# A change to a kernel

A Trainium2 kernel in raw Bass. Each change is traced through the code before it is run; then its result is given, and at the end why.

## The inputs

From the reference program:

~~~python
D_MODEL = 1024
BATCH = 1
SEQ = 256
DEPTH = 2
HEAD_DIM = 64
EPS = 1e-6
MLA_HEADS = 8
MLA_NOPE = 64
MLA_ROPE = 32
MLA_V = 64
Q_LORA = 384
KV_LORA = 256
ROPE_THETA = 10000.0
Q_BLOCK = 128
DIL_HEADS = 8
DIL_PATTERNS = ((128, 1), (512, 4), (2048, 16))
DIL_BLOCK = max(w // d for (w, d) in DIL_PATTERNS)
MOBA_HEADS = 16
MOBA_BLOCK = 256
MOBA_TOPK = 3
MOBA_QCHUNK = 16
D_FF = 4 * D_MODEL
PLE_DIM = 256
N_EVEN = (DEPTH + 1) // 2
N_ODD = DEPTH // 2
EVEN_IN = Q_LORA + KV_LORA + MLA_ROPE + 3 * DIL_HEADS * HEAD_DIM
EVEN_MIX = MLA_HEADS * MLA_V + DIL_HEADS * HEAD_DIM
ODD_MIX = MOBA_HEADS * HEAD_DIM
GRID_W = 64
CTX_LEN = 256
CONV_W = 1024
CONV_K = 3
N_HEADS = 8
N_KV_HEADS = 2
HEAD_DIM_2 = 128
GROUP = N_HEADS // N_KV_HEADS
ROPE_AXIS_DIM = HEAD_DIM_2 // 2
ROPE_PAIRS = ROPE_AXIS_DIM // 2
ATTN_SCALE = HEAD_DIM_2 ** -0.5
GLA_HEADS = 4
GLA_DK = D_MODEL // 2
GLA_DV = D_MODEL
GLA_DKH = GLA_DK // GLA_HEADS
GLA_DVH = GLA_DV // GLA_HEADS
GLA_RANK = 16
def setup_inputs(seed=0):
    out = dict(first_inputs(seed))
    for name, value in second_inputs(seed + 1).items():
        if name != "x":
            out[name + "_2"] = value
    return out
def setup_inputs(seed=0):
    import zlib
    import numpy as np
    out = dict(_drawn_inputs(seed))
    spreads = {}
    factors = {'e_cq_norm': 8.0,
     'e_ckv_norm': 5.026,
     'e_qn_nope': 8.0,
     'e_qn_rope': 8.0,
     'e_kn_nope': 8.0,
     'e_kn_rope': 8.0,
     'e_dil_qn': 5.114,
     'e_dil_kn': 5.759,
     'o_qn': 7.651,
     'o_kn': 5.922,
     'ple_norm': 6.004,
     'g_pre_2': 3.747,
     'g_post_2': 7.265,
     'q_norm_g_2': 200.0,
     'k_norm_g_2': 200.0,
     'b_decay_fwd_2': 64.0,
     'b_decay_bwd_2': 64.0,
     'gla_norm_g_2': 200.0,
     'b_gate_2': 8.0}
    for name, (base, spread) in spreads.items():
        noise = np.random.default_rng([zlib.crc32(name.encode()), seed]).standard_normal(out[name].shape)
        drawn = base * np.exp(spread * noise) if base else spread * noise
        out[name] = jnp.asarray(drawn.astype(out[name].dtype))
    for name, factor in factors.items():
        out[name] = (out[name] * factor).astype(out[name].dtype)
    return out
~~~

## The kernel

This version passes the check below. Parts that the changes do not touch are left out, as marked.

~~~python
from contextlib import ExitStack
import concourse.bass as bass
from concourse import mybir
F32 = mybir.dt.float32
F32R = mybir.dt.float32r
I32 = mybir.dt.int32
ALU = mybir.AluOpType
ACT = mybir.ActivationFunctionType
AX = mybir.AxisListType.X
P = 128
D = 1024
KC = D // P
S = 256
NT = S // P
EPS = 1e-6
RSQRT_SEED = float(0x5F3759DF)
BLK = 512
# ... lines 18 to 21 left out
ADA_W = 3 * D // (2 * FF_STEPS)
# ... lines 23 to 25 left out
Q_LORA, KV_LORA, ROPE, NOPE, HD = 384, 256, 32, 64, 64
# ... lines 27 to 31 left out
MLA_D = NOPE + ROPE
# ... lines 33 to 37 left out
        self.base, self.i = {}, 0
    def now(self, sem):
        return self.base.get(sem.name, 0)
    def next(self, sem, n=1):
        self.base[sem.name] = self.base.get(sem.name, 0) + n
        return self.base[sem.name]
# ... lines 44 to 62 left out
    def std(w, row=lambda i: 0, col=lambda i: 0):
# ... lines 64 to 78 left out
    for layer in range(2):
# ... lines 80 to 96 left out
GH, GDK, GDV, RANK = 4, 128, 256, 16
# ... lines 98 to 105 left out
TT = TOK // P
LEVELS = [P >> (n + 1) for n in range(7)]
TILES = {0: [2, 3, 0, 1], 1: [3, 2, 1, 0]}
# ... lines 109 to 113 left out
def second_plan(io):
# ... lines 115 to 122 left out
    for layer in range(2):
        w, n = io["w_in_2"][layer], layer
        def gated(name, b, br):
            return (f"{name}{n}", 1, [std(w, C_MG + b * D + half * BLK) for half in range(2)] + [std(br, half * BLK) for half in range(2)])
# ... lines 127 to 140 left out
def mixer_kernel(nc, io, out):
    plan = weight_plan(io) + second_plan(io)
    quads = [(name, sizes(q)) for name, _, qs in plan for q in qs]
    with ExitStack() as ctx:
        def sb(name, shape, dt=F32):
            return ctx.enter_context(nc.sbuf_tensor(name, shape, dt))
        def sem(name):
            return ctx.enter_context(nc.semaphore(name))
# ... lines 149 to 151 left out
        ATH = sb("ATH", [P, KC, 2 * S], F32R)
        ATL = sb("ATL", [P, KC, 2 * S], F32R)
# ... lines 154 to 158 left out
        bank = [ctx.enter_context(nc.psum_tensor(f"bank{b}", [P, BLK], F32)) for b in range(8)]
# ... lines 160 to 163 left out
        ident = cst("ident")
# ... lines 165 to 176 left out
        QKT = view(2 * 2 * S).rearrange("p (b n) -> p b n", b=2)
# ... lines 178 to 216 left out
        SPARE = sb("SPARE", [P, BLK])
        MOD = sb("MOD", [P, 2, 3 * KC, 2])
# ... lines 219 to 224 left out
        cond_sig, ada_used, ada_acc, ada_sums = (sem(n) for n in ("cond_sig", "ada_used", "ada_acc", "ada_sums"))
# ... lines 226 to 231 left out
        bank_free = [sem(f"bank_free{b}") for b in range(8)]
# ... lines 233 to 243 left out
        gated = sem("gated")
        zeroed = sem("zeroed")
        stored = sem("stored")
        BTH = sb("BTH", [P, KC, TOK], F32R)
        BTL = sb("BTL", [P, KC, TOK], F32R)
        TABLES = [[SPACE[:, 0:2 * KEYS], ARENA[:, a:a + 2 * KEYS]] for a in (NT * EVEN_IN + 4 * NT * MLA_D, NT * 3 * ODD_W + 4 * NT * MLA_D)]
        EBL = sb("EBL", [P, 2, TT])
        TMPA = sb("TMPA", [P, 1])[:, :]
        one = cst("ones")[:, 0:1]
        def at(base, n, pattern=None, **kw):
# ... lines 254 to 259 left out
        GBC = at(14848, 2 * D, "p (v n) -> p v n", v=2)
# ... lines 261 to 274 left out
        STATE = at(16384, 6 * GDV, "p (d s v) -> p d s v", d=2, s=3)
# ... lines 276 to 286 left out
        G = [at(base, 4 * TOK, "p (c n) -> p c n", c=4) for base in (10240, 4096)]
# ... lines 288 to 316 left out
        ada_taken, x_ss, x_diag, x_turned, x_val, x_new = (sem(n) for n in ("ada_taken", "x_ss", "x_diag", "x_turned", "x_val", "x_new"))
        o_done, o_squared, g_bc, g_bcast = (sem(n) for n in ("o_done", "o_squared", "g_bc", "g_bcast"))
        sig_done, bt_ready, inputs_ready, z_read = sem("sig_done"), sem("bt_ready"), sem("inputs_ready"), sem("z_read")
        tri_in, tri_ready = sem("tri_in"), sem("tri_ready")
        g_pre, g_logs, g_la, g_qb, g_kc, g_diff, g_exp = (sem(n) for n in ("g_pre", "g_logs", "g_la", "g_qb", "g_kc", "g_diff", "g_exp"))
        g_keys, g_kturned, g_kready, g_pair, g_level = (sem(n) for n in ("g_keys", "g_kturned", "g_kready", "g_pair", "g_level"))
        g_min, g_abs, g_normed, piece_out, z_out = (sem(n) for n in ("g_min", "g_abs", "g_normed", "piece_out", "z_out"))
        g_outer, g_state, g_att, g_out, g_rows, g_turned = (sem(n) for n in ("g_outer", "g_state", "g_att", "g_out", "g_rows", "g_turned"))
# ... lines 325 to 330 stand in the diff
            T = Tally()
            def load_modulation(layer, i, k):
                row, column = k % SLOTS * 2 * P, i * 2 * ADA_W + k // SLOTS * ADA_W
                src = io["w_ada_2"][layer][row:row + 2 * P, bass.ds(column, ADA_W)].rearrange("(c p) n -> p c n", p=P)
                sp.wait_ge(ada_used, T.next(ada_used))
                sp.dma_start(ADA[k % ADA_BUFS].rearrange("p (c n) -> p c n", c=2), src).then_inc(ada_landed[k % ADA_BUFS], 16)
            def load_table(layer, i):
                at = (T_DIL, T_MOBA)[layer] + 2 * i * KEYS
                if i >= 2:
                    sp.wait_ge(max_ready, layer * 2 * HEADS_E + 2 * (i - 1))
                elif layer:
                    sp.wait_ge(ada_sums, 1)
                sp.dma_start(TABLES[layer][i % 2], io["tables"][:, at:at + 2 * KEYS]).then_inc(table_in[i % 2], 16)
            def load_quads(qs, i, modulation=None, tables={}):
                for n, quad in enumerate(qs):
                    for slot, (w, row, column, k, width) in enumerate(quad):
                        for table in tables.get(n * SLOTS + slot, ()):
                            load_table(*table)
                        src = w[bass.ds(row(i), k * P), bass.ds(column(i), width)].rearrange("(c p) n -> p c n", p=P)
                        sp.wait_ge(lo_split, T.next(lo_split))
                        sp.dma_start(RAW[:, slot, 0:k * width].rearrange("p (c n) -> p c n", c=k), src) \
                            .then_inc(raw_landed[slot], 16)
                        if modulation is not None and n * SLOTS + slot in ADA_AFTER:
                            load_modulation(modulation, i, ADA_AFTER.index(n * SLOTS + slot))
# ... lines 355 to 361 stand in the diff
                elif name == "ukv":
                    load_quads(qs, 0, tables={3: [(0, 1)]})
# ... lines 364 to 371 left out
                else:
                    modulation = int(name[-1]) if name in ("ff0", "ff1") else None
# ... lines 374 to 377 left out
            for t in range(NT):
                sp.wait_ge(out_rows, t + 1)
                sp.dma_start(out[0][t * P:(t + 1) * P, :], h[:, t, :]).then_inc(stored, 16)
            sp.wait_ge(stored, 16 * NT)
        @block.gpsimd
        def _(pool):
            T = Tally()
            nc.gpsimd.memset(ZERO[:, :], 0.0).then_inc(zeroed, 1)
            def gla(layer):
                tq = TOK if layer == 0 else S
                steps = 4 + (len(LEVELS) - 1) * (tq // S) + 1
                for i in range(GH):
# ... lines 390 to 392 left out
                    nc.gpsimd.tensor_tensor(K2X, k, k, ALU.add).then_inc(g_kc, 1)
# ... lines 394 to 397 left out
                    nc.gpsimd.tensor_tensor(P1[:, 1, :, 0:tq], P1[:, 1, :, 0:tq], q, ALU.mult).then_inc(g_qb, 1)
# ... lines 399 to 402 left out
        def _(act):
# ... lines 404 to 410 left out
            def hi_unit(slot, k, width):
                act.wait_ge(raw_landed[slot], T.next(raw_landed[slot], 16))
                n = k * width
                nc.scalar.activation(WHI[:, slot, 0:n], RAW[:, slot, 0:n], ACT.Copy).then_inc(hi_split, 1)
            order = [q for _, q in quads] + [None]
            def segment(name, groups, work=lambda j, base: None, after={}):
                at = [n for n, _ in quads].index(name)
                n, qs = next((n, qs) for s, n, qs in plan if s == name)
                own = [q for q in quads if q[0] == name]
                nothing = lambda base: None
                def step(i, j, nxt):
                    base = T.now(gemm_step)
                    after.get((i, j, -1), nothing)(base)
                    for slot, (k, width) in enumerate(nxt or []):
                        if slot == SLOTS - 1:
                            work(j, base)
                        act.wait_ge(gemm_step, base + (slot + 1) * groups[j])
                        hi_unit(slot, k, width)
                        after.get((i, j, slot), nothing)(base)
                    if nxt is None:
                        work(j, base)
                    T.next(gemm_step, SLOTS * groups[j])
                for i in range(n):
                    T.i = i
                    for j in range(len(own)):
                        step(i, j, order[at] if j + 1 == len(own) and i + 1 < n else order[at + j + 1])
            def chunks_out(src, dst, gains=None):
                act.wait_ge(turned, T.next(turned))
                if gains is None:
                    nc.scalar.activation(dst, src[:, :].rearrange("p (c n) -> p c n", c=2), ACT.Copy).then_inc(chunk_val, 1)
# ... lines 441 to 456 left out
            def heads(pairs):
                def operands(i):
                    d, kind = pairs[i]
                    for par in range(2) if d == MLA_D else (i % 2,):
                        act.wait_ge(qk_turned, T.next(qk_turned))
                        nc.scalar.activation(QKT[0:d, par, 0:S], bank[par][0:d, 0:S], ACT.Copy)
                        nc.scalar.activation(QKT[0:d, par, S:2 * S], bank[par][0:d, S:2 * S], ACT.Copy,
                                             scale=GQK[0:d, kind:kind + 1]).then_inc(qk_ready, 1)
# ... lines 465 to 467 left out
                nc.scalar.activation(PIN.rearrange("p t n -> p (t n)"), bank[7][:, :], ACT.Copy).then_inc(p_val, 1)
# ... lines 469 to 598 left out
            for layer in range(2):
# ... lines 600 to 639 left out
                def gla_pair(i, p, *which):
                    if p:
                        act.wait_ge(g_level, (layer * GH + i) * (1 + len(LEVELS)) + 2 * p + 1)
                    for t in which:
                        if t >= nq:
                            continue
                        act.wait_ge(g_diff, T.next(g_diff))
                        for l in range(2):
                            dst, src = P2[:, l, t, :, :].rearrange("p k n -> p (k n)"), bank[t % 2][:, l * 2 * P:(l + 1) * 2 * P]
                            half = LEVELS[2 * p + l]
                            last = nc.scalar.activation(dst.rearrange("p (m e x) -> p m e x", e=2, x=half),
                                                        src.rearrange("p (e m x) -> p m e x", e=2, x=half), ACT.Exp)
                        last.then_inc(g_exp, 1)
# ... lines 653 to 657 left out
                def taken(q, u):
# ... lines 659 to 666 left out
                    nc.scalar.activation(dst, src, ACT.Copy, scale=scale).then_inc(piece_out, 1)
# ... lines 668 to 716 left out
                def sigmoid_g(b, rooms=G):
                    def work(j, base):
                        if j == 1 and b == 2:
                            act.wait_ge(z_read, layer + 1)
                        if j < 2 and b == 1:
                            act.wait_ge(bt_ready, layer * 10 + 3 + j)
                        if j < 2:
                            for c in range(4):
                                act.wait_ge(gemm_step, base + 4 * (SLOTS - 1) + c + 1)
                                nc.scalar.activation(rooms[j][:, c, 0:tq], bank[c][:, 0:tq], ACT.Sigmoid,
                                                     bias=col("b_gate_2", (layer * 3 + b) * KC + j * 4 + c)).then_inc(bank_free[c], 1)
                        if j == 1 and b == 1 and layer == 0:
                            act.wait_ge(inputs_ready, 2)
                            load_decay(1)
                            act.dma_start(MASK, io["mask"]).then_inc(mask_in, 16)
                    return work
                segment(f"mgc{layer}", [4] * 4, sigmoid_g(2, GC))
                def square_heads(room, count, w):
                    def work(j, base):
                        block = j
                        for c in range(count):
                            act.wait_ge(gemm_step, base + count * (SLOTS - 1) + c + 1)
                            nc.scalar.activation(room[:, bass.ds(block * 4 * TOK + c * TOK, w)], bank[c][:, 0:w], ACT.Square).then_inc(a_sq, 1)
# ... lines 740 to 762 left out
                def gate_taken(u):
                    act.wait_ge(gemm_step, steps1 + u + 1)
                    nc.scalar.activation(ZA[u][:, 0:tq], bank[7][:, 0:tq], ACT.Copy).then_inc(z_out, 1)
# ... lines 766 to 778 left out
                segment(f"mgb{layer}", [4] * 4, sigmoid_g(1, GA))
                def conv_z(j, base):
# ... lines 781 to 797 stand in the diff
                        o_square(v, t, 1)
                    if layer == 0:
# ... lines 800 to 806 left out
                def out_work(j, base):
                    if j == 0:
                        for n in range(nq):
                            act.wait_ge(gemm_step, base + nq * (SLOTS - 1) + n + 1)
                            o_square(n // 2, n % 2, 0)
# ... lines 812 to 818 stand in the diff
        @block.vector
        def _(dve):
# ... lines 821 to 824 left out
            weights = iter([(slot, k * width) for _, n, qs in plan for _ in range(n) for q in qs for slot, (k, width) in enumerate(sizes(q))])
            def lo(count, between=lambda: None):
                for _ in range(count):
                    slot, n = next(weights, (None, 0))
                    if n:
                        dve.wait_ge(hi_split, T.next(hi_split))
                        V.tensor_tensor(WLO[:, slot, 0:n], RAW[:, slot, 0:n], WHI[:, slot, 0:n], ALU.subtract).then_inc(lo_split, 1)
                    between()
# ... lines 833 to 858 left out
            def rows_out(dst, base, units, banks, width=BLK, scaled_by=None, squared=False):
                for t in range(NT):
# ... lines 861 to 868 left out
                    last.then_inc(bank_free[banks + t], 1)
                    T.next(bank_free[banks + t])
            def add_rows(base, units, cols, banks):
                for t in range(NT):
                    block_done(base, 0, units, t)
                    last = V.tensor_tensor(h[:, t, cols], h[:, t, cols], bank[banks + t][:, :], ALU.add)
                    last.then_inc(bank_free[banks + t], 1)
# ... lines 876 to 1159 left out
            for layer in range(2):
# ... lines 1161 to 1178 left out
                def modulation(i, k, c):
                    if c == 0:
                        dve.wait_ge(ada_landed[k % ADA_BUFS], T.next(ada_landed[k % ADA_BUFS], 16))
                    n = 2 * (k % SLOTS) + c
                    w = ADA[k % ADA_BUFS][:, c * ADA_W:(c + 1) * ADA_W]
                    for v in range(2):
                        a, s = ACC[v][:, bass.ds(i * 2 * ADA_W + k // SLOTS * ADA_W, ADA_W)], CTMP[:, 2 * n + v:2 * n + v + 1]
                        last = V.tensor_scalar(a, w, s, None, ALU.mult) if n == 0 else \
                            V.scalar_tensor_tensor(a, w, s, a, ALU.mult, ALU.add)
                    if c:
                        last.then_inc(ada_used, 1)
                    drain()
# ... lines 1191 to 1242 left out
                dve.wait_ge(ada_sums, T.next(ada_sums))
# ... lines 1244 to 1246 left out
                V.tensor_tensor(MOD[:, layer, late:3 * KC, :], bank[0][:, 0:2 * MOD_STEP].rearrange("p (c v) -> p c v", v=2),
                                b_ada[:, late:3 * KC, :].to_broadcast([P, MOD_STEP, 2]), ALU.add).then_inc(bank_free[0], 1)
# ... lines 1249 to 1258 left out
                for b in range(2):
# ... lines 1260 to 1268 left out
                    for t in range(NT):
                        n = 2 * (1 - b) + t
                        dve.wait_ge(bank_free[n], T.next(bank_free[n]) + 1)
# ... lines 1272 to 1297 left out
            def freed(ins, c):
                ins.then_inc(bank_free[c], 1)
                T.next(bank_free[c])
            for layer in range(2):
                tq = TOK if layer == 0 else S
                nq = tq // P
                sides = ((0, slice(0, S)), (1, slice(S, TOK)))
# ... lines 1305 to 1323 left out
                orders = [TILES[d] for d in range(2)]
# ... lines 1325 to 1361 left out
                def gla_place(m):
                    drain()
                    dve.wait_ge(g_level, T.next(g_level))
                    V.memset(TMPA, 0.0)
                    mask = MASK[:, m * P:(m + 1) * P].rearrange("p (o n) -> p o n", o=1).to_broadcast([P, nq, P])
# ... lines 1367 to 1382 stand in the diff
                    last.then_inc(g_state, 1)
                def gla_squares():
                    dve.wait_ge(g_out, T.next(g_out))
                    o = [bank[6 + t // 2][:, t % 2 * GDV:(t % 2 + 1) * GDV] for t in range(nq)]
# ... lines 1387 to 1396 left out
                def gla_rows():
                    o = [bank[6 + t // 2][:, t % 2 * GDV:(t % 2 + 1) * GDV] for t in range(nq)]
                    for t in range(nq):
                        last = V.tensor_scalar(ON[:, t, :], o[t], GR[:, t:t + 1], None, ALU.mult)
                    last.then_inc(g_rows, 1)
                def gla_gains(i):
                    for c in range(2):
                        dve.wait_ge(g_turned, T.next(g_turned))
                        last = V.tensor_scalar(VG[:, 0:nq, bass.ds(i * GDV + c * P, P)], bank[6 + c][:, 0:tq].rearrange("p (t n) -> p t n", t=nq),
                                               col("gla_norm_g_2", layer * 2 + c), None, ALU.mult)
                    last.then_inc(g_normed, 1)
                    drain()
                gla_min(6)
# ... lines 1410 to 1421 stand in the diff
                    gla_place(2)
                    gla_level(2, i)
# ... lines 1424 to 1446 left out
                gla_place(2)
                gla_level(2, GH - 1)
# ... lines 1449 to 1455 stand in the diff
                gla_place(5)
# ... lines 1457 to 1462 stand in the diff
                lo(1)
                gla_gains(GH - 1)
# ... lines 1465 to 1499 left out
                def gated(first, then=lambda n: None, rooms=G, gate=None):
                    def branch(n, c):
                        dve.wait_ge(bank_free[c], T.now(bank_free[c]) + 1)
                        y, o, g = Y[:, n * 4 + c, 0:tq], bank[c][:, 0:tq], rooms[n][:, c, 0:tq]
                        if first:
                            freed(V.tensor_tensor(y, g, o, ALU.mult), c)
                        else:
                            freed(V.tensor_tensor(WG[:, 0:tq], g, o, ALU.mult), c)
                            drain()
                            V.tensor_tensor(y, y, WG[:, 0:tq], ALU.add)
                            drain()
                    for n in range(2):
                        for c in range(4):
                            T.next(bank_free[c])
                        T.next(gemm_step, 4 * SLOTS)
                        if gate:
                            gate(n)
                        else:
                            lo(SLOTS)
                    for n in range(2):
                        groups(n, branch)
                        then(n)
                    drain()
# ... lines 1523 to 1528 left out
                def rotate(r):
# ... lines 1530 to 1533 left out
                    V.tensor_tensor(QS[:, r, 0:S], QS[:, r, 0:S], ROTW[:, r, :], ALU.add).then_inc(a_q, 1)
# ... lines 1535 to 1584 left out
                for c in range(TT):
                    dve.wait_ge(gemm_step, base + TT * (SLOTS - 1) + c + 1)
# ... lines 1587 to 1656 left out
                def weigh(v, t, half):
                    dve.wait_ge(o_squared, T.next(o_squared))
                    n, at = 4 * half + 2 * v + t, slice(half * BLK, (half + 1) * BLK)
                    V.tensor_tensor(OTMP[v][:, t, at], bank[n][:, :], GBC[:, v, at], ALU.mult).then_inc(bank_free[n], 1)
                    T.next(bank_free[n])
                def post(v):
                    V.tensor_tensor(OS, OSS[:, v, :, 0], OSS[:, v, :, 1], ALU.add)
                    drain()
                    V.tensor_scalar(OS, OS, EPS, None, ALU.add)
                    drain()
                    rsqrt(ORS, OS, nt1[:, 0:NT])
                    for t in range(NT):
                        V.scalar_tensor_tensor(rows[v][:, t, :], OTMP[v][:, t, :], ORS[:, t:t + 1], rows[v][:, t, :], ALU.mult, ALU.add) \
# ... lines 1670 to 1675 stand in the diff
                    weigh(1, 0, 1)
                    weigh(1, 1, 1)
# ... lines 1678 to 1696 left out
        def _(pe):
            T = Tally()
            mm, turn = nc.tensor.matmul, nc.tensor.transpose
# ... lines 1700 to 1705 left out
            def unit(slot, ready=None):
                pe.wait_ge(lo_split, T.next(lo_split) + SLOTS)
                if ready is not None:
                    pe.wait_ge(*ready)
            def rows_unit(slot, k, width, b0, c0, first, last, a, tok, acc, ready):
                unit(slot, ready)
                for t in range(NT):
                    if first and not acc:
                        pe.wait_ge(bank_free[b0 + t], T.next(bank_free[b0 + t]))
# ... lines 1715 to 1720 left out
            def rows_block(units, width, b0, chunk0=0, tok=0, ready=None, acc=False, a=(ATH, ATL), after={}):
                c0 = chunk0
                for u, (slot, k) in enumerate(units):
                    rows_unit(slot, k, width, b0, c0, u == 0, u == len(units) - 1, a, tok, acc, ready and ready[u])
                    c0 += k
                    if u in after:
                        after[u]()
# ... lines 1728 to 1735 left out
            def cols_block(ready=None, tok=0, width=S, after={}):
                for slot in range(SLOTS):
                    unit(slot, ready and ready[slot])
                    for j in range(BLK // P):
                        if slot == 0:
                            pe.wait_ge(bank_free[j], T.next(bank_free[j]))
# ... lines 1742 to 1749 left out
            std_units = [(s, 2) for s in range(SLOTS)]
# ... lines 1751 to 1769 left out
            def heads(pairs, stages, order):
                def operands(i):
                    room = stages[i % 2]
# ... lines 1773 to 1787 left out
                ready = next_ready()
                ready = [ready[1], ready[1], ready[2], ready[3]]
                for par in range(2):
                    pe.wait_ge(bank_free[par], T.now(bank_free[par]) + 1)
# ... lines 1792 to 1798 left out
                for par in range(2, 4):
                    pe.wait_ge(bank_free[par], T.now(bank_free[par]) + 1)
                for i in range(n + 1):
                    if i == n:
                        T.next(max_ready, 2)
                    if i < n:
                        apart = pairs[i][0] == MLA_D
                        for par in range(2):
# ... lines 1807 to 1810 left out
                            room = QKT[0:MLA_D, par, :] if apart else QKT[par * HD:(par + 1) * HD, i % 2, :]
                            q, k = room[:, 0:S], room[:, S:2 * S]
                            mm(bank[2 + par][:, 0:P], q[:, 0:P], k[:, 0:P], start=True, stop=True)
                            mm(bank[2 + par][:, P:KEYS], q[:, P:S], k, start=True, stop=True).then_inc(scored, 1)
# ... lines 1815 to 1824 left out
                    if i > 0:
# ... lines 1826 to 1828 left out
                        for par in range(2):
# ... lines 1830 to 1835 left out
                            mm(o[:, HD:2 * HD], p[:, 2 * P:KEYS], value(1, e + par), start=False, stop=True).then_inc(head_out, 1)
# ... lines 1837 to 1842 left out
            ready = next_ready()
# ... lines 1844 to 1847 left out
            for layer in range(2):
                if layer == 0:
# ... lines 1850 to 1854 left out
                    ready = next_ready()
# ... lines 1856 to 1864 left out
                    ready, turn_last = heads(dil + mla, [STAGE0, STAGE1[0]], (2, 3, 0, 1))
                else:
# ... lines 1867 to 1870 left out
                    ready, turn_last = heads(moba, [STAGE0, STAGE1[1]], (0, 1, 2, 3))
# ... lines 1872 to 1883 left out
                for i in range(FF_STEPS):
# ... lines 1885 to 1890 left out
                    for j in range(2):
                        ending = i == FF_STEPS - 1
                        if ending and j == 1:
                            ready = next_ready()
                        rows_block(std_units, BLK, 4 + 2 * j, tok=S, ready=hidden, acc=True, after={1: turn_first} if ending and j else {})
                        if ending:
                            for b in range(4 + 2 * j, 6 + 2 * j):
                                mm(bank[b][:, :], ZERO[0:1, 0:P], ZERO[0:1, :], start=False, stop=True, skip_group_check=True) \
                                    .then_inc(acc_open, 1)
                def modulation(v):
                    for n in range(MOD_STEP):
                        at = ((FF_STEPS - 1) * MOD_STEP + n) * P
                        last = mm(bank[0][:, 2 * n + v:2 * n + v + 1], ACC[v][:, at:at + P], cst("ones")[:, 0:1], start=True, stop=True)
                    return last
# ... lines 1905 to 1915 stand in the diff
                        if b < 4:
                            pe.wait_ge(bank_free[b], T.now(bank_free[b]) + 1)
                    for g in range(KC // 2):
                        for c in range(2 * g, 2 * g + 2):
                            for t in range(NT):
                                o = (c % 2) * S + t * P
                                last = mm(bank[XBANKS[v][g]][:, o:o + P], rows[v][:, t, c * P:(c + 1) * P], DIAGX[:, v, t, :], start=True, stop=True)
                        last.then_inc(x_turned, 1)
# ... lines 1924 to 1930 stand in the diff
            def cols_product(groups, rhs, width, b0=0, ready=None, wcols=BLK, after={}):
                rh, rl = rhs
                for slot in range(SLOTS):
                    unit(slot, ready and ready[slot])
                    for j in range(groups):
                        if slot == 0:
                            pe.wait_ge(bank_free[j], T.next(bank_free[j]))
                        for c in range(2):
                            w = slice(c * wcols + j * P, c * wcols + (j + 1) * P)
                            last = product(bank[j][:, 0:width], WHI[:, slot, w], WLO[:, slot, w], rh[:, 2 * slot + c, 0:width],
                                           rl[:, 2 * slot + c, 0:width], slot == 0 and c == 0, slot == SLOTS - 1 and c == 1)
                        last.then_inc(gemm_step, 1)
                    after.get(slot, lambda: None)()
            def rows_product(width, ready=None, after={}):
                for slot in range(SLOTS):
                    unit(slot, ready and ready[slot])
                    for t in range(TT):
                        if slot == 0:
                            pe.wait_ge(bank_free[t], T.next(bank_free[t]))
# ... lines 1950 to 1959 left out
            def keys_product(context, latent):
                pe.wait_ge(x_val, T.next(x_val, KC) - KC // 2)
                for slot in range(SLOTS):
                    unit(slot, context[slot])
                    for j, b in enumerate(XBANKS[1]):
                        if slot == 0:
                            pe.wait_ge(bank_free[b], T.next(bank_free[b]))
# ... lines 1967 to 1971 left out
                for slot in range(SLOTS):
                    pe.wait_ge(*latent[slot])
                    for j, b in enumerate(XBANKS[1]):
                        for c in range(2):
                            w = slice(c * BLK + j * P, c * BLK + (j + 1) * P)
# ... lines 1977 to 1991 stand in the diff
                    for t in range(nq):
                        if slot == 0:
                            pe.wait_ge(bank_free[t], T.next(bank_free[t]))
                        for c in range(2):
                            w, tk = slice(c * BLK, (c + 1) * BLK), slice(t * P, (t + 1) * P)
# ... lines 1997 to 2004 stand in the diff
                    for slot in range(SLOTS):
                        if t == tiles[0]:
# ... lines 2007 to 2016 left out
            for layer in range(2):
                tq = TOK if layer == 0 else S
                nq = tq // P
                AT, BT = (ATH, ATL), (BTH, BTL)
# ... lines 2021 to 2072 left out
                def gla_pair(i, p, *which):
                    for t in which:
                        if t >= nq:
                            continue
                        exps_done(i, 4 + p * nq + t - 1)
                        for d in range(2):
                            at0 = TRI_LEVEL + (2 * p + d) * 2 * P
                            columns = TRI[:, at0:at0 + 2 * P].rearrange("p (l k n) -> p l k n", l=2, k=2)
                            whole, first, apart = bank[t % 2][:, :], P // 2 * (1 - d), P // 2 * (1 + 2 * d)
                            o = bass.AP(whole.tensor, whole.offset + first, [list(whole.ap[0]), [2 * P, 2], [apart, 2], [1, P // 2]])
                            last = gla_sums(i, o, d, t, columns)
                        last.then_inc(g_diff, 1)
# ... lines 2085 to 2109 left out
                def gla_turn():
                    pe.wait_ge(g_keys, T.next(g_keys))
                    for d in range(2):
                        for t in range(TT):
                            last = turn(bank[4 + d][:, t * P:(t + 1) * P], P1[:, 0, d, t * P:(t + 1) * P], ident)
                    last.then_inc(g_kturned, 1)
                o = [bank[6 + t // 2][:, t % 2 * GDV:(t % 2 + 1) * GDV] for t in range(nq)]
                def values(i):
                    return [VG[:, t, bass.ds(i * GDV, GDV)] for t in range(TT)]
                def gla_outer(i):
# ... lines 2120 to 2130 stand in the diff
                        pe.wait_ge(g_normed, T.next(g_normed))
                    opened = set()
                    for n in range(1, TT):
                        pe.wait_ge(g_state, T.next(g_state))
                        for d in range(2):
                            t = TILES[d][n]
# ... lines 2137 to 2145 left out
                def gla_rows():
                    pe.wait_ge(g_rows, T.next(g_rows))
                    for c in range(2):
                        for t in range(nq):
                            last = turn(bank[6 + c][:, t * P:(t + 1) * P], ON[:, t, c * P:(c + 1) * P], ident)
                        last.then_inc(g_turned, 1)
                for b in (2, 3):
                    pe.wait_ge(bank_free[b], T.now(bank_free[b]) + 1)
# ... lines 2154 to 2164 left out
                gla_pair(0, 0, 0, 1)
                gla_turn()
                gla_pair(0, 0, 2, 3)
                columns(0, 3, 0)
# ... lines 2169 to 2177 stand in the diff
                    gla_scores(2, i)
                    pe.wait_ge(g_min, 2 * (layer * GH + i + 2))
                    pe.wait_ge(g_abs, 2 * (layer * GH + i + 2))
                    columns(i + 1, 0, 0)
                    gla_pair(i, 1, 2, 3)
# ... lines 2183 to 2200 left out
                    gla_pair(i + 1, 0, 2, 3)
                    value_tile(i + 1, 3)
                    gla_rows()
                    columns(i + 1, 3, 0)
# ... lines 2205 to 2213 stand in the diff
                gla_pair(i, 1, 2, 3)
                columns(GH, 0, 1)
                gla_scores(3, i)
                gla_pair(i, 2, 0, 1)
# ... lines 2218 to 2225 left out
                gla_scores(7, i)
                columns(GH, 2, 1)
# ... lines 2228 to 2246 stand in the diff
                    mm(o, cst("rot"), q, start=True, stop=True).then_inc(a_rot, 1)
                def key_sums():
                    pe.wait_ge(a_sq, T.next(a_sq, AKV))
                    for n in range(AKV * TT):
                        last = mm(bank[4][:, AH * nq + n:AH * nq + n + 1], SQK[:, n * P:(n + 1) * P], one_col, start=True, stop=True)
# ... lines 2252 to 2336 left out
                gate_unit(7, 1)
                gated(branch_ready())
# ... lines 2339 to 2345 stand in the diff
                    turn_x(1)
INV_TURN = float(1.0 / (2.0 * 3.141592653589793))
# ... lines 2348 to 2383 left out
    half = ROPE // 2
# ... lines 2385 to 2439 left out
~~~

## The check

Each version is built for the chip and then run in the instruction-level simulator with its race detector on. The run must end, and the outputs must be finite and agree with the reference within bounds. A version can fail by a data race, a semaphore race, a deadlock, NaN or inf, wrong values, a read of memory that it has not written, or a refusal by the build. The simulator fills memory that was never written with NaN and refuses most reads of bytes that still belong to an earlier tile. The race detector takes semaphore waits and drains, with what follows from them, as order. Queue order serves between TensorE's matmuls and transposes, except in the row-tile case below; on another engine it does not order a compute instruction's write after an earlier compute instruction's read, whatever the distance. It also counts as data races, when nothing orders them, two engines on one PSUM bank and 32-partition quadrant, reads included; two matmuls from different row tiles of one tiling mode into one bank and quadrant; and two Pool instructions in which different Q7 cores both read or both write the same 16 partitions, the cores being counted from each operand's start partition. A wait on an engine's compute instruction covers its earlier compute instructions. Most reads of SBUF or PSUM bytes last written under another tensor's name are refused, padding included.

## Change 1, to the kernel above

~~~diff
--- before.py
+++ after.py
@@ -325,6 +325,9 @@
         a_sq, a_sums, a_stored, a_diag, a_bc, a_gain, a_rot, a_q, a_score = (sem(n) for n in ("a_sq", "a_sums", "a_stored", "a_diag", "a_bc", "a_gain", "a_rot", "a_q", "a_score"))
         a_max, a_exp, a_norm, a_turned, a_pt, a_out = (sem(n) for n in ("a_max", "a_exp", "a_norm", "a_turned", "a_pt", "a_out"))
         out_rows = sem("out_rows")
+        g_short, g_rows_out, g_rows_in = sem("g_short"), sem("g_rows_out"), sem("g_rows_in")
+        GROWS = SPARE[0:2 * KC, 0:P]
+        gate_store = nc.dram_tensor("gate_store", (2, KC, 2, P), F32, kind="Internal").ap()
         block = ctx.enter_context(nc.Block())
         @block.sync
         def _(sp):
@@ -355,7 +358,17 @@
             for half in range(2):
                 columns = slice(half * BLK, (half + 1) * BLK)
                 sp.dma_start(h[:, :, columns], io["x"][0][:, columns].rearrange("(t p) n -> p t n", p=P)).then_inc(x_in[half], 16)
+            def load_gate_rows(layer, sides):
+                sp.wait_ge(g_bc, layer + 1)
+                sp.dma_start(gate_store[layer].rearrange("c v n -> (c v) n"), GROWS).then_inc(g_rows_out, 16)
+                sp.wait_ge(bt_ready, layer * 10 + 6)
+                sp.wait_ge(g_rows_out, 16 * (layer + 1))
+                for v in range(sides):
+                    row = gate_store[layer][:, v, :].rearrange("(o c) n -> o c n", o=1).to_broadcast([P, KC, P])
+                    sp.dma_start(GBC[:, v, :].rearrange("p (c n) -> p c n", c=KC), row).then_inc(g_rows_in, 16)
             for name, n, qs in plan:
+                if name in ("out0", "out1"):
+                    load_gate_rows(int(name[-1]), 2 - int(name[-1]))
                 if name == "uq":
                     sp.dma_start(CAUSAL, io["tables"][:, T_CAUSAL:T_CAUSAL + KEYS]).then_inc(causal_in, 16)
                     load_quads(qs, 0, tables={3: [(0, 0)]})
@@ -781,17 +794,16 @@
                     if j == 3:
                         sigmoid_z(SIGC, 1)(j, base)
                 segment(f"conv{layer}", [4] * 4, conv_z)
-                segment(f"mga{layer}", [4] * 4, sigmoid_g(0))
+                def gate_rows(base):
+                    act.wait_ge(g_short, layer + 1)
+                    nc.scalar.activation(GROWS, bank[4][0:2 * KC, 0:P], ACT.Copy).then_inc(g_bc, 1)
+                segment(f"mga{layer}", [4] * 4, sigmoid_g(0), {(0, 0, 1): gate_rows})
                 tiles = [(1, 0), (1, 1), (0, 0), (0, 1)][4 - nq:]
                 def o_square(v, t, half):
                     if half:
                         act.drain()
                     nc.scalar.activation(JUNK[:, v, t * BLK:(t + 1) * BLK], bank[4 * half + 2 * v + t][:, :], ACT.Square, scale=D ** -0.5,
                                          accum_out=OSS[:, v, t, half:half + 1]).then_inc(o_squared, 1)
-                def gate_rows(base):
-                    for b in range(nq):
-                        act.wait_ge(g_bc, T.next(g_bc))
-                        nc.scalar.activation(GBC[:, b // 2, b % 2 * BLK:(b % 2 + 1) * BLK], bank[4 + b][:, :], ACT.Copy).then_inc(bank_free[4 + b], 1)
                 def early_tiles(base):
                     for v, t in tiles[:-1]:
                         act.wait_ge(o_done, T.next(o_done))
@@ -812,7 +824,7 @@
                     else:
                         act.wait_ge(gemm_step, base + SLOTS)
                         o_square(0, 1, 1)
-                segment(f"out{layer}", [nq, 1], out_work, {(0, 0, 0): gate_rows, (0, 1, -1): early_tiles})
+                segment(f"out{layer}", [nq, 1], out_work, {(0, 1, -1): early_tiles})
                 if layer == 0:
                     x_affine(1, 1)
                     new_squares(0)
@@ -1367,16 +1379,18 @@
                     V.copy_predicated(ATT[:, 0:tq].rearrange("p (t n) -> p t n", t=nq), mask,
                                       bank[4 + m % 2][:, 0:tq].rearrange("p (t n) -> p t n", t=nq)).then_inc(g_att, 1)
                 def gla_states():
-                    dve.wait_ge(g_qb, T.next(g_qb))
                     dve.wait_ge(g_outer, T.next(g_outer))
                     for d in range(2):
                         last = V.tensor_copy(STATE[:, d, 0, :], bank[4 + d][:, 0:GDV])
                     last.then_inc(g_state, 1)
                     drain()
+                    dve.wait_ge(g_qb, T.next(g_qb))
+                    dve.wait_ge(g_outer, T.next(g_outer))
                     for d, o in enumerate(orders):
                         last = V.scalar_tensor_tensor(STATE[:, d, 1, :], STATE[:, d, 0, :], EBL[:, d, o[1]:o[1] + 1], bank[4 + d][:, GDV:2 * GDV], ALU.mult, ALU.add)
                     last.then_inc(g_state, 1)
                     drain()
+                    dve.wait_ge(g_outer, T.next(g_outer))
                     for d, o in enumerate(orders):
                         last = V.scalar_tensor_tensor(STATE[:, d, 2, :], STATE[:, d, 1, :], EBL[:, d, o[2]:o[2] + 1],
                                                       bank[2][:, d * GDV:(d + 1) * GDV], ALU.mult, ALU.add)
@@ -1410,12 +1424,11 @@
                 lo(1)
                 gla_decays(0)
                 gla_keys(0)
-                lo(2)
                 gla_level(0, 0)
                 gla_level(1, 0)
                 for i in range(GH - 1):
                     gla_states()
-                    lo(1)
+                    lo(1 if i else 3)
                     gla_place(0)
                     gla_min()
                     gla_place(1)
@@ -1449,7 +1462,6 @@
                 gla_level(3, GH - 1)
                 gla_place(3)
                 gla_place(4)
-                lo(1)
                 gla_level(4, GH - 1)
                 gla_level(5, GH - 1)
                 lo(1)
@@ -1457,6 +1469,7 @@
                 gla_place(6)
                 gla_level(6, GH - 1)
                 gla_place(7)
+                lo(1)
                 gla_squares()
                 gla_roots()
                 gla_rows()
@@ -1670,6 +1683,7 @@
                             .then_inc(out_rows if layer else x_new, 1)
                 lo(SLOTS)
                 T.next(gemm_step, nq * SLOTS + SLOTS)
+                dve.wait_ge(g_rows_in, 16 * (2 if layer == 0 else 3))
                 for n in range(nq):
                     weigh(n // 2, n % 2, 0)
                 if layer == 0:
@@ -1905,11 +1919,13 @@
                 p_split = (p_ready, T.next(p_ready))
                 rows_block([(0, 1), (1, 1)], BLK, 0, ready=[p_split] * 2, a=(BTH, BTL))
                 turn_second()
-                rows_block([(2, 1), (3, 1)], BLK, 2, a=(BTH, BTL))
-                pe.wait_ge(ada_acc, T.next(ada_acc))
-                pe.wait_ge(bank_free[0], T.next(bank_free[0]))
-                modulation(0).then_inc(ada_taken, 1)
-                modulation(1).then_inc(ada_sums, 1)
+                def modulation_first():
+                    pe.wait_ge(ada_acc, T.next(ada_acc))
+                    pe.wait_ge(bank_free[0], T.next(bank_free[0]))
+                    modulation(0).then_inc(ada_taken, 1)
+                def modulation_second():
+                    modulation(1).then_inc(ada_sums, 1)
+                rows_block([(2, 1), (3, 1)], BLK, 2, a=(BTH, BTL), after={0: modulation_first})
                 def turn_x(v):
                     pe.wait_ge(x_diag, T.next(x_diag))
                     for b in XBANKS[v]:
@@ -1924,7 +1940,7 @@
                 def turn_context():
                     pe.wait_ge(chunk_val, T.now(turned))
                     turn_x(1)
-                rows_block(std_units, BLK, 2, ready=ready)
+                rows_block(std_units, BLK, 2, ready=ready, after={0: modulation_second})
                 if layer == 0:
                     ready = next_ready()
                 rows_block(std_units, BLK, 0, after={0: turn_context} if layer else {2: turn_first})
@@ -1977,15 +1993,8 @@
                             last = product(bank[b][:, 0:S], WHI[:, slot, w], WLO[:, slot, w], ATH[:, 2 * slot + c, 0:S], ATL[:, 2 * slot + c, 0:S],
                                            slot == 0 and c == 0, slot == SLOTS - 1 and c == 1)
                         last.then_inc(gemm_step, 1)
-            def gate_rows(layer, sides):
-                for v in range(sides):
-                    for half in range(2):
-                        b = 4 + 2 * v + half
-                        pe.wait_ge(bank_free[b], T.next(bank_free[b]))
-                        for c in range(4):
-                            column = MOD[:, layer, 2 * KC + 4 * half + c, v:v + 1]
-                            last = mm(bank[b][:, c * P:(c + 1) * P], column.to_broadcast([P, P]), ident, start=True, stop=True)
-                        last.then_inc(g_bc, 1)
+            def gate_rows(layer):
+                mm(bank[4][0:2 * KC, 0:P], MOD[:, layer, 2 * KC:3 * KC, :].rearrange("p c v -> p (c v)"), ident, start=True, stop=True).then_inc(g_short, 1)
             def out_products(layer, nq, ready):
                 for slot in range(SLOTS):
                     unit(slot, ready[slot])
@@ -1997,8 +2006,6 @@
                             last = product(bank[t][:, :], ATH[:, 2 * slot + c, tk], ATL[:, 2 * slot + c, tk], WHI[:, slot, w], WLO[:, slot, w],
                                            slot == 0 and c == 0, slot == SLOTS - 1 and c == 1)
                         last.then_inc(gemm_step, 1)
-                    if slot == 0:
-                        gate_rows(layer, nq // NT)
                 tiles = [2, 3, 0, 1][4 - nq:]
                 for t in tiles:
                     pe.wait_ge(bank_free[4 + t], T.next(bank_free[4 + t]))
@@ -2120,11 +2127,11 @@
                     v = values(i)
                     pe.wait_ge(g_kready, T.next(g_kready))
                     pe.wait_ge(*outside(i, 2))
-                    for d in range(2):
-                        for n, room in enumerate((bank[4 + d][:, 0:GDV], bank[4 + d][:, GDV:2 * GDV], bank[2][:, d * GDV:(d + 1) * GDV])):
-                            t = TILES[d][n]
+                    for n in range(TT - 1):
+                        for d in range(2):
+                            t, room = TILES[d][n], (bank[4 + d][:, 0:GDV], bank[4 + d][:, GDV:2 * GDV], bank[2][:, d * GDV:(d + 1) * GDV])[n]
                             last = mm(room, P1[:, 0, d, t * P:(t + 1) * P], v[t], start=True, stop=True)
-                    last.then_inc(g_outer, 1)
+                        last.then_inc(g_outer, 1)
                 def gla_inter(i):
                     pe.wait_ge(g_qb, T.next(g_qb))
                     if i:
@@ -2169,9 +2176,12 @@
                 for i in range(GH - 1):
                     gla_outer(i)
                     columns(i, 3, 1)
+                    if layer:
+                        gla_pair(i, 1, 0, 1)
                     gla_inter(i)
                     gla_scores(0, i)
-                    gla_pair(i, 1, 0, 1)
+                    if layer == 0:
+                        gla_pair(i, 1, 0, 1)
                     pe.wait_ge(*outside(i, 3))
                     gla_pre(i + 1)
                     gla_scores(1, i)
@@ -2205,9 +2215,12 @@
                 i = GH - 1
                 gla_outer(i)
                 columns(i, 3, 1)
+                if layer:
+                    gla_pair(i, 1, 0, 1)
                 gla_inter(i)
                 gla_scores(0, i)
-                gla_pair(i, 1, 0, 1)
+                if layer == 0:
+                    gla_pair(i, 1, 0, 1)
                 gla_scores(1, i)
                 gla_scores(2, i)
                 columns(GH, 0, 0)
@@ -2228,19 +2241,18 @@
                 gla_values(i)
                 columns(GH, 3, 0)
                 columns(GH, 3, 1)
-                gla_rows()
                 T.next(g_normed)
                 pe.wait_ge(*outside(GH, 3))
                 def branch_ready():
                     first = T.next(bt_ready)
                     second = T.next(bt_ready)
                     return [(bt_ready, first)] * 2 + [(bt_ready, second)] * 2
-                def gated(b):
+                def gated(b, after={}):
                     for n in range(2):
-                        cols_product(4, AT, tq)
+                        cols_product(4, AT, tq, after={} if n else after)
                     for n in range(2):
                         cols_product(4, BT, tq, ready=b)
-                gated(branch_ready())
+                gated(branch_ready(), {0: gla_rows})
                 one_col = cst("ones")[:, 0:1]
                 def rotated(o, q):
                     pe.wait_ge(a_gain, T.next(a_gain))
@@ -2339,7 +2351,7 @@
                 for _ in range(2):
                     for _ in range(4):
                         cols_product(4, AT, tq)
-                gated(branch_ready())
+                gated(branch_ready(), {0: lambda: gate_rows(layer)})
                 ready = [(bt_ready, T.next(bt_ready)) for s in range(SLOTS)]
                 out_products(layer, nq, ready)
                 if layer == 0:
~~~

### Trace

1. The hunks, in order.
- 325: new semaphores `g_short`, `g_rows_out`, `g_rows_in`; `GROWS = SPARE[0:16, 0:128]`; DRAM `gate_store` (2, 8, 2, 128).
- 355: SP `load_gate_rows` before `out0`/`out1`: GROWS to DRAM, then a broadcast into GBC.
- 781, 812: ScalarE `gate_rows` now copies `bank[4][0:16, 0:128]` to GROWS inside `mga`; the old GBC copies from banks 4..7 go.
- 1367: `gla_states` waits `g_outer` three times; the `g_qb` wait moves after the first stage.
- 1410 to 1457: `lo` calls move.
- 1670: VectorE waits `g_rows_in` before `weigh`.
- 1905, 1924: `modulation(0)` and `modulation(1)` (bank 0) become hooks in two `rows_block` calls.
- 1977, 1997, 2339: TensorE `gate_rows` becomes one matmul into bank 4, in the last `gated`.
- 2120: `gla_outer` increments `g_outer` once per `n`.
- 2169, 2205: `gla_pair(i, 1, 0, 1)` precedes `gla_inter` in layer 1.
- 2228: the last `gla_rows` becomes a hook in the first `gated`.

2. `gla_outer` against `gla_states`. `STATE` has `s=3` and `TILES` four entries, so TT = 4 and `range(TT - 1)` is n = 0, 1, 2. Three increments meet three waits per head, so the counts agree. TensorE issues, with no wait between them:
- n=0: `bank[4][:, 0:256]`, `bank[5][:, 0:256]`, then `g_outer` reaches 1.
- n=1: `bank[4][:, 256:512]`, `bank[5][:, 256:512]`, then 2.
- n=2: `bank[2][:, 0:256]`, `bank[2][:, 256:512]`, then 3.

VectorE, head 0 of layer 0: `dve.wait_ge(g_outer, T.next(g_outer))` asks for 1, then `V.tensor_copy(STATE[:, d, 0, :], bank[4 + d][:, 0:GDV])` reads banks 4 and 5 on all 128 partitions.

3. Is that read ordered with the n=1 matmuls into the same banks? The wait for 1 covers the n=0 matmuls and earlier TensorE work only. The n=1 matmuls wait on nothing: the only waits in `gla_outer` are `g_kready` and `outside(i, 2)`, both above the loop. `g_state` is first waited on in `gla_inter`, after `gla_outer`. The VectorE lines after the last `g_outer` wait of the previous head cannot cover matmuls that are issued later; the head's own first wait is the only link, and it stops at n=0. The columns are disjoint (0:256 against 256:512), but the Trainium skill, PSUM — Partial Sum Buffer, states that a different address in the same bank and quadrant still collides. The keys `P1[:, 0, d, t*P:(t+1)*P]` have 128 columns, so the matmul writes all four quadrants. The old code incremented once after all six matmuls, and that ordering is now gone. One earlier VectorE wait could hide it: `gla_level(0, 0)` and `gla_level(1, 0)` are left out, but they precede `gla_states` and likely wait only for work that follows from TensorE work issued before `gla_outer(0)`. Finding: a TensorE write and a VectorE read on banks 4 and 5, unordered, on every head (values 1, 4, 7, 10, then 13 onward in layer 1).

4. Second and third stages. Stage two waits for 2 and reads `bank[4 + d][:, GDV:2 * GDV]` while n=2 writes bank 2, a different bank. Stage three waits for 3 and reads bank 2 after both writes. The `g_qb` wait still precedes the first use of `EBL`. These two stages are ordered.

5. The modulation hooks come earlier in the run. `modulation(v)` writes `bank[0][:, 2n+v]` with `start=True, stop=True`; the surrounding `rows_block` calls use `b0 = 2`, banks 2 and 3, so no open group shares bank 0. `modulation_first` keeps the waits `ada_acc` and `bank_free[0]`. The reader of bank 0 waits `ada_sums`, which still rides on the last matmul of `modulation(1)`, and the next `rows_block(std_units, BLK, 0, ...)` waits `bank_free[0]` for the `MOD` add. Can it hang? `ada_sums` now needs unit 0 of the following block, hence its `lo_split` and `ready[0]`; `ada_acc` is now needed before unit (3, 1). Whether VectorE issues those before its `ada_sums` wait lies in lines 1191 to 1242, left out.

6. `lo` totals. Before the loop `lo(2)` goes; in the loop i=0 gets `lo(3)` instead of `lo(1)`: total 2+1+1+1 = 5 before, 3+1+1 = 5 after. One `lo(1)` moves from after `gla_place(4)` to after `gla_place(7)`, total unchanged. At i=0 `gla_states` precedes `lo(3)` and needs only `gla_outer(0)`; whether `columns(0, 3, 0)` has its unit by then depends on the left-out `columns`.

7. New gate matmul. `lhsT` is `MOD[:, layer, 16:24, :]`, contiguous, [128, 16]; `ident` is [128, 128]; output is 16 partitions from 0, fp32 PSUM, index `(c v)`, matching `gate_store[layer]` as `(c v) n`. The copy is ScalarE PSUM to SBUF, legal, and GROWS is written under the name SPARE before SP reads it after `g_bc` ≥ layer+1. The matmul has no `bank_free[4]` wait; the last reader of bank 4 before `mga`, and other users of SPARE, are left out. The later TensorE write to bank 4+t in `out_products` follows `gemm_step`-linked weights that ScalarE splits after the copy, since the hook runs at (0, 0, 1) of `mga`; `lo_split` carries that order.

8. `bank_free[4..7]` tallies. Removed per bank: one ScalarE increment and one TensorE `T.next` wait, so the pair cancels on TensorE. In layer 1 `nq` = 2 removes banks 4 and 5 on both sides. VectorE's tally for those banks in `weigh` only counts and does not wait. `g_bc` loses `g_bc` waits on ScalarE and TensorE increments together; it now counts 1 per layer.

9. DMA chain. Layer 0: store, `g_rows_out` ≥ 16, two loads bring `g_rows_in` to 32, and VectorE waits 32, the full count. Layer 1: `g_rows_out` ≥ 32, one load, 48, VectorE waits 48. The layer 1 load into GBC follows `g_bc` ≥ 2, long after layer 0's `weigh`. GBC at 14848 is a shared region guarded by `bt_ready` ≥ layer·10+6; most of its earlier users are left out. The layer 1 ScalarE rewrite of GROWS follows VectorE's wait for 32, which follows the store's completion.

10. `gla_rows` hook: banks 6 and 7, while `cols_product` uses banks 0 to 3. `gla_gains` needs `g_turned`, now behind unit 0 of the next segment; the `lo(1)` after `gla_place(7)` and the one before `gla_gains(GH - 1)` precede it on VectorE. The layer 1 move of `gla_pair(i, 1, 0, 1)` writes banks 0 and 1 behind its own `exps_done` wait.

11. Weighing. The bank conflict of step 3 rests on printed lines and holds on every schedule, because no wait or drain orders the pair. It is met at head 0 of layer 0 in the second part. The possible hang of step 5 would come earlier but has no printed support, and steps 6 to 10 lie at or after the conflict or depend on left-out lines. The forecast is a data race on PSUM banks 4 and 5 between the n=1 matmul of `gla_outer` and the `tensor_copy` of `gla_states`.

Verdict before the run: it fails with a data race (chance of passing: 6 in 100).

### Result

The version failed with a data race.

~~~text
PsumBankConflict: PSUM bank conflict (core 0): DVE READ(bank4) and the earlier PE WRITE(bank4) both use PSUM bank 4, partitions 0-31, and nothing orders them: the earlier instruction is PE instruction #4349 and engine DVE is only synchronized with PE instructions through #4348.
Prior Instruction I-14751 :  PE Matmult out=[dt.float32@bank4_set+256:[[512, 128], [1, 256]]] in=[dt.float32@ARENA_set+3072:[[19456, 128], [1, 256]], dt.float32@ARENA_set+12672:[[19456, 128], [1, 128]]] start_tensor_calc=True stop_tensor_calc=True tile_size=(128, 128) tile_position=(0, 0) 
Current Instruction I-6771 : DVE TensorCopy wait:S[g_outer]>=1 out=[dt.float32@ARENA_set+16384:[[19456, 128], [1, 256]]] in=[dt.float32@bank4_set:[[512, 128], [1, 256]]] 
~~~

## Trying a fix

Step 3 found it: PE #4349 is the n=1 matmul into bank4+256, while `g_outer` ≥ 1 covers only #4348, n=0, before the `STATE` copy reads bank 4. The first increment must follow n=1; n=2 uses only bank 2 and may keep its own.

~~~diff
--- before.py
+++ after.py
@@ -1386,5 +1386,4 @@
                     drain()
                     dve.wait_ge(g_qb, T.next(g_qb))
-                    dve.wait_ge(g_outer, T.next(g_outer))
                     for d, o in enumerate(orders):
                         last = V.scalar_tensor_tensor(STATE[:, d, 1, :], STATE[:, d, 0, :], EBL[:, d, o[1]:o[1] + 1], bank[4 + d][:, GDV:2 * GDV], ALU.mult, ALU.add)
@@ -2132,5 +2131,6 @@
                             t, room = TILES[d][n], (bank[4 + d][:, 0:GDV], bank[4 + d][:, GDV:2 * GDV], bank[2][:, d * GDV:(d + 1) * GDV])[n]
                             last = mm(room, P1[:, 0, d, t * P:(t + 1) * P], v[t], start=True, stop=True)
-                        last.then_inc(g_outer, 1)
+                        if n:
+                            last.then_inc(g_outer, 1)
                 def gla_inter(i):
                     pe.wait_ge(g_qb, T.next(g_qb))
~~~

Both reads of banks 4 and 5 now follow n=0 and n=1; n=2 writes only bank 2, read after the second wait. Two increments meet two waits per head, so the tally holds. VectorE still starts the states before n=2 is known to be done. The remaining risk lies later: the unguarded gate matmul into bank 4, other users of `SPARE`, the GBC loads and the moved `lo` calls rest partly on left-out lines and have not yet been reached. Chance of passing: 72 in 100.

The patched version passed the check.

The run confirms that nothing else in the change fails the check; the patched version was not run on a chip. The patch cures the fault: the first `g_outer` increment now follows n=1, the last matmuls of `gla_outer` into banks 4 and 5. It gives up one of the three increments, and with it the overlap of the `STATE` copy with the n=1 matmuls. The n=2 matmuls may still overlap the first two stages. No hunk was tested alone.

## Why change 1 failed

The deciding rule comes from the Trainium skill, PSUM — Partial Sum Buffer: two engines on one bank and quadrant must be ordered, even at disjoint columns. The earlier passing kernel had the same layout, protected by the single increment after all six matmuls.

A chip would be harmed when the two overlap in time (not run): that page reports `PSUM_COLLISION`, status 1004, and wrong data for colliding readers.

The trace in hindsight. Step 3 decided it, and its finding holds.

Steps 5, 6, 7 and 9 rested on left-out lines, as did step 3's placing of `gla_level(0, 0)` and `gla_level(1, 0)`; the message settles the latter, since it shows no later synchronization of VectorE with TensorE. The patched version changes only `gla_states` and `gla_outer`, so its pass closes, for the simulator, the hang doubted in step 5, the `columns` doubt in step 6, the missing `bank_free[4]` wait and the other users of `SPARE` in step 7, and the GBC reuse in step 9. Step 6 erred in one detail: `gla_states` does not need only `gla_outer(0)`, because its second stage also waits on `g_qb`. The message reports bank 4 at head 0 of layer 0 only. Bank 5 and the later heads of the finding were not reported, and for the later heads the VectorE lines are partly left out; the same increment orders them all in the patched version.

To carry over. When one increment after a group of matmuls is split into one per stage, list the PSUM bank and quadrant that each later stage writes and check that none is a bank and quadrant that the reader touches after an earlier increment, unless another wait orders the two; disjoint columns do not separate them.
